# A change to a kernel

A Trainium2 kernel in Tile. Each change is traced through the code before it is run; then its result is given, and at the end why.

## The inputs

From the reference program:

~~~python
D_MODEL = 1024
BATCH = 1
SEQ = 512
DEPTH = 2
N_MIXERS = 2
N_A_LAYERS = (DEPTH + 1) // 2
N_B_LAYERS = DEPTH // 2
ATT_HEADS = 16
ATT_KV_HEADS = 4
HEAD_DIM = D_MODEL // ATT_HEADS
GROUP = ATT_HEADS // ATT_KV_HEADS
IDX_HEADS = 8
IDX_DIM = 64
TOPK_MAX = 256
Q_BLOCK = 128
ROPE_THETA = 10000.0
Q_COLS = ATT_HEADS * HEAD_DIM
KV_COLS = ATT_KV_HEADS * HEAD_DIM
IQ_COLS = IDX_HEADS * IDX_DIM
IK_COLS = IDX_DIM
IW_COLS = IDX_HEADS
IN_COLS = Q_COLS + 2 * KV_COLS + IQ_COLS + IK_COLS + IW_COLS
RWKV_HEAD = 64
RWKV_HEADS = D_MODEL // RWKV_HEAD
DECAY_LORA = 64
ICL_LORA = 64
GATE_LORA = 160
LNX_EPS = 64e-5
D_FF = 4 * D_MODEL
NORM_EPS = 1e-6
DEPTH_2 = 1
MIX_WIDTH = D_MODEL
CONV_WIDTH = MIX_WIDTH // 2
CONV_GROUPS = 8
CONV_K = 3
MLSTM_HEADS = 4
MLSTM_V_DIM = (MIX_WIDTH - CONV_WIDTH) // MLSTM_HEADS
MLSTM_QK_DIM = MLSTM_V_DIM // 2
CHUNK = 128
D_FF_2 = 2816
FFN_RESIDUAL_SCALE = 0.5
EPS = 1e-6
NEG_INF = -1e30
W_IN_COLS = sum(IN_SIZES)
def setup_inputs(seed=0):
    out = dict(first_inputs(seed))
    for name, value in second_inputs(seed + 1).items():
        if name != "x":
            out[name + "_2"] = value
    return out
def setup_inputs(seed=0):
    import zlib
    import numpy as np
    out = dict(_drawn_inputs(seed))
    spreads = {}
    factors = {'rwkv_w1': 6.418,
     'rwkv_w2': 6.699,
     'rwkv_lnx_w': 4.32,
     'rwkv_lnx_b': 3.651,
     'conv_b_2': 4.972,
     'gate_i_bias_2': 8.0,
     'mlstm_norm_2': 3.249,
     'norm_ffn2_post_2': 3.633}
    for name, (base, spread) in spreads.items():
        noise = np.random.default_rng([zlib.crc32(name.encode()), seed]).standard_normal(out[name].shape)
        drawn = base * np.exp(spread * noise) if base else spread * noise
        out[name] = __import__('jax').numpy.asarray(drawn.astype(out[name].dtype))
    for name, factor in factors.items():
        out[name] = (out[name] * factor).astype(out[name].dtype)
    return out
~~~

## The kernel

This version passes the check below. Parts that the changes do not touch are left out, as marked.

~~~python
from contextlib import ExitStack
import concourse.bass as bass
import concourse.tile as tile
from concourse import mybir
from concourse._compat import with_exitstack
F32 = mybir.dt.float32
F32R = mybir.dt.float32r
AF = mybir.ActivationFunctionType
OP = mybir.AluOpType
PSUM = bass.MemoryType.PSUM
D = 1024
T = 512
# ... lines 13 to 35 left out
def on(k, f):
    return lambda i: f() if i == k else None
class Unit:
    def __init__(self, w, at, per):
        self.w, self.at, self.per = w, at, per
# ... lines 41 to 47 left out
class Weights:
    def __init__(self, k, raw, split, items, groups, raws, bufs):
        self.k, self.nc, self.raw, self.split = k, k.nc, raw, split
        self.raws, self.bufs = raws, bufs
# ... lines 52 to 59 left out
        for n in groups:
            first = len(self.units)
            at = {}
# ... lines 63 to 72 left out
        self.tiles, self.parts, self.free = {}, {}, set()
    def fetch(self, upto):
        while self.fetched < min(upto, len(self.units)):
            ap, n = self.units[self.fetched][:2]
            t = self.raw.tile([128, 1024], F32, name="wraw")
            self.nc.sync.dma_start(t[:, :n], ap)
            self.tiles[self.fetched] = t
            self.fetched += 1
    def first(self):
        self.fetched = 2
        for u in range(2):
            self.tiles[u] = self.raw.tile([128, 1024], F32, name="wraw")
        def fetch(h):
            for u in range(2):
                ap, n = self.units[u][:2]
                s = slice(h * n // 2, (h + 1) * n // 2)
                self.nc.sync.dma_start(self.tiles[u][:, s], ap[:, s])
        return fetch
    def split_one(self):
        u, h = self.halves[self.done]
        self.fetch(u + 1)
        _, _, f, at, per = self.units[u]
        hi = self.split.tile([128, 512], F32R, name="whi")
# ... lines 96 to 119 left out
    def get(self):
        _, _, _, at, per = self.units[self.taken]
        self.taken += 1
        return Unit(self, at, per)
class Kernel:
    def __init__(self, ctx, tc, aps, out):
# ... lines 126 to 129 left out
        self.xp = ctx.enter_context(tc.tile_pool(name="xp", bufs=1))
# ... lines 131 to 167 left out
        st = ExitStack()
        self.xgp = st.enter_context(tc.tile_pool(name="xgp", bufs=1, side="right"))
        raw = st.enter_context(tc.tile_pool(name="wraw", bufs=3, side="right"))
        split = st.enter_context(tc.tile_pool(name="wsplit", bufs=6, side="right"))
# ... lines 172 to 178 left out
        self.xg = [None] * NB
# ... lines 180 to 190 left out
    def sq(self, m, x):
# ... lines 192 to 198 left out
    def rsqrt4(self, s, scale, eps=EPS):
        nc = self.nc
        v, y, t = (self.small.tile([128, 4], F32, name=n) for n in ("sv", "sy", "stt"))
        nc.vector.tensor_scalar(v, s, scale, eps, op0=OP.mult, op1=OP.add)
# ... lines 203 to 219 left out
    def stats_in_two(self, out=None, scale=1.0):
        nc = self.nc
        rs = self.rs if out is None else out
        ps = self.stp.tile([128, T], F32, name="st")
# ... lines 224 to 226 left out
        y = self.rsqrt4(ps[:, 0:4], 1.0 / D)
        if scale != 1.0:
            nc.vector.tensor_scalar(y, y, scale, None, op0=OP.mult)
        self.rsT = y
        yield
        pb = self.stp.tile([128, T], F32, name="st")
# ... lines 233 to 236 left out
    def mm3(self, ps, w, x, start, stop):
        nc = self.nc
        nc.tensor.matmul(ps, w[0], x[0], start=start, stop=False)
        nc.tensor.matmul(ps, w[0], x[1], start=False, stop=False)
        nc.tensor.matmul(ps, w[1], x[0], start=False, stop=stop)
    def product(self, xs, cols=128, n=1, pool=None, hook=None):
        pool = pool or self.mmp
        cols = [cols] * n if isinstance(cols, int) else cols
        ws = [self.w.get() for _ in cols]
        ps = [pool.tile([128, T], F32, name="mm") for _ in cols]
        K = len(xs)
        self.w.ahead()
        for k in range(K):
            for p, w, c in zip(ps, ws, cols):
                self.mm3(p[:c], w(k * c, c), xs[k], k == 0, k == K - 1)
                if (k + 1) * c % w.per == 0:
                    w.release(k * c // w.per)
            if k == (K - 1) // 2:
                self.w.ahead()
            if hook:
                hook(k)
        return ps
    def mlp(self, nxt, nff=32, G=8):
        nc, tc = self.nc, self.tc
        with ExitStack() as st:
            self.mmp = st.enter_context(tc.tile_pool(name="mm_m", bufs=6, space=PSUM))
            self.stp = st.enter_context(tc.tile_pool(name="st_m", bufs=1, space=PSUM))
# ... lines 264 to 266 left out
            xg = self.xg
            for g in range(nff // G):
                us = []
                f = 0
                while f < G:
                    n = 2 if (g == 0 and f == 0) else 1
                    ps = self.product(xg, n=n, hook=self.stats_beside if n == 2 else None)
                    for p in ps:
# ... lines 275 to 278 left out
                        nc.vector.scalar_tensor_tensor(t, p, 0.0, self.rs, op0=OP.max, op1=OP.mult)
                        nc.scalar.activation(u, t, AF.Square)
                        nc.scalar.activation(hi, t, AF.Square)
                        nc.vector.tensor_sub(lo, u, hi.bitcast(F32))
                        us.append((hi, lo))
                    f += n
                last = g == nff // G - 1
                if last and self.xg_pool:
                    self.xg_st.close()
# ... lines 288 to 290 left out
                for m in range(NB):
                    p, = self.product(us)
# ... lines 293 to 295 left out
    def final(self, nxt):
        nc, tc = self.nc, self.tc
        with ExitStack() as st:
            self.stp = st.enter_context(tc.tile_pool(name="st_f", bufs=1, space=PSUM))
# ... lines 300 to 303 left out
            for m in range(NB):
                nc.vector.scalar_tensor_tensor(self.x[m], self.x[m], self.v("final_norm", m), rs,
                                               op0=OP.mult, op1=OP.mult)
                blk(m)
    def squares_only(self):
        def block(m):
            self.sq(m, self.x[m])
        return block
    def post(self, h, g, scale, nxt, pool):
# ... lines 313 to 315 left out
        self.stats(rs, scale)
        blk = nxt() if nxt else lambda m: nc.sync.dma_start(self.out[:, m, :], self.x[m])
        for m in range(NB):
            (nc.gpsimd if m % 3 == 1 else nc.vector).tensor_mul(h[m], h[m], rs)
            nc.vector.scalar_tensor_tensor(self.x[m], h[m], self.v(g, m), self.x[m], op0=OP.mult, op1=OP.add)
# ... lines 321 to 323 left out
    def swiglu(self, g, nxt, groups=(8, 8, 6)):
        nc, tc = self.nc, self.tc
        with ExitStack() as st:
            self.mmp = st.enter_context(tc.tile_pool(name="mm_s", bufs=6, space=PSUM))
            self.stp = st.enter_context(tc.tile_pool(name="st_s", bufs=1, space=PSUM))
# ... lines 329 to 333 left out
            xg = self.xg
            def unit(pg, pu):
# ... lines 336 to 345 left out
                us.append((hi, lo))
            for gi, G in enumerate(groups):
                us = []
                if gi == 0:
                    pg, pu, p2 = self.product(xg, n=3, hook=lambda k: self.stats_beside(k, at=(7, 8)))
                    p3, = self.product(xg, hook=lambda k: self.stats_beside(k, lambda: unit(pg, pu), (8, 1)))
                    unit(p2, p3)
                while len(us) < G:
                    unit(*self.product(xg), *self.product(xg))
                last = gi == len(groups) - 1
                for m in range(NB):
                    p, = self.product(us)
# ... lines 358 to 361 left out
                    if last:
                        self.sq(m, h[m])
            self.post(h, g, 0.5, nxt, tp)
    def dsa(self, nxt):
        nc, tc = self.nc, self.tc
        ident = self.c("ident")
        out = ExitStack()
        ap = out.enter_context(tc.tile_pool(name="a_1", bufs=1))
        wp = out.enter_context(tc.tile_pool(name="a_w", bufs=6))
        tp = out.enter_context(tc.tile_pool(name="a_t", bufs=2))
        xg = self.xg
        Q = [ap.tile([128, T], F32R, name=f"q{i}") for i in range(16)]
        kk = [(ap.tile([128, T], F32R, name=f"kh{n}"), ap.tile([128, T], F32R, name=f"kl{n}")) for n in range(4)]
        V = [ap.tile([128, 4, 4, 128], F32R, name=f"v{i}") for i in range(2)]
        for v in V:
# ... lines 377 to 384 left out
        ps_st = ExitStack()
        self.mmp = ps_st.enter_context(tc.tile_pool(name="mm_a", bufs=2, space=PSUM))
        psS = ps_st.enter_context(tc.tile_pool(name="ps_s", bufs=2, space=PSUM))
        psO = ps_st.enter_context(tc.tile_pool(name="ps_o", bufs=2, space=PSUM))
        st_st = ExitStack()
        self.stp = st_st.enter_context(tc.tile_pool(name="st_a", bufs=2, space=PSUM))
        def work():
            return wp.tile([128, T], F32, name="e")
# ... lines 393 to 432 left out
        def index_weights():
            pw = psS.tile([128, T], F32, name="mm")
            for t in range(4):
                nc.tensor.transpose(pw[:, t * 32:(t + 1) * 32], wi[:, t * 128:(t + 1) * 128], ident[:32, :32])
            for t in range(4):
                nc.vector.tensor_scalar(wn[:, t], pw[:, t * 32:t * 32 + 8], self.rsT[:, t:t + 1],
                                        8 ** -0.5 * 64 ** -0.5, op0=OP.mult, op1=OP.mult)
        def index_scores(h):
            for t in (1, 2, 3):
                n = 128 * (t + 1)
                p = psS.tile([128, T], F32, name="mm")
# ... lines 444 to 447 left out
                if h == 0:
                    nc.vector.tensor_scalar(isc[t], rel[:, :n], w, None, op0=OP.mult)
                else:
                    nc.vector.scalar_tensor_tensor(isc[t], rel[:, :n], w, isc[t], op0=OP.mult, op1=OP.add)
# ... lines 452 to 454 left out
                yield
        def top_k():
            m8 = [None] + [tp.tile([128, 8], F32, name=f"m8{t}", bufs=1) for t in (1, 2, 3)]
            for _ in range(16):
                for t in (1, 2, 3):
                    nc.vector.max(m8[t], isc[t])
                yield
                for t in (1, 2, 3):
                    nc.vector.match_replace(isc[t], m8[t], isc[t], TAKEN)
                    yield
            for t in (1, 2, 3):
                nc.vector.tensor_scalar(isc[t], isc[t], 0.5 * TAKEN, -BIG, op0=OP.is_gt, op1=OP.mult)
        P, po = {}, {}
        def begin(h, t):
            n = 128 * (t + 1)
            p = psS.tile([128, T], F32, name="mm")
# ... lines 471 to 473 left out
            st = wp.tile([128, 4], F32, name="pst")
            nc.vector.tensor_tensor_reduce(e[:, :n], p[:, :n], bias[t], -0.125, -TAKEN, op0=OP.add, op1=OP.min,
                                           accum_out=st[:, 0:1])
            P[h, t] = (e, st)
        def exponentials(h, t):
            n = 128 * (t + 1)
            e, st = P[h, t]
            nc.scalar.activation(e[:, :n], e[:, :n], AF.Exp, bias=st[:, 0:1], scale=-1.0, accum_out=st[:, 1:2])
        def normalise(h, t):
            n = 128 * (t + 1)
            e, st = P[h, t]
            nc.vector.reciprocal(st[:, 2:3], st[:, 1:2])
            nc.gpsimd.tensor_mul(e[:, :n], e[:, :n], st[:, 2:3].to_broadcast([128, n]))
        def turn(h, t):
            e, _ = P.pop((h, t))
# ... lines 489 to 495 left out
        def values(h, c):
            j, half = divmod(h, 2)
# ... lines 498 to 502 left out
            self.mm3(p[:, c * 128:], [v[:, c, n] for v in V], x, half == 0 and c == 0, half == 1 and c == 3)
            if half == 1 and c == 3:
                nc.scalar.copy(Q[2 * j], po[j])
                nc.vector.tensor_sub(Q[2 * j + 1], po.pop(j), Q[2 * j].bitcast(F32))
        def attention():
            items = [(h, t) for h in range(16) for t in range(4)]
            n = len(items)
            for i in range(n + 10):
# ... lines 511 to 520 left out
                yield
# ... lines 522 to 524 left out
        def index():
            for h in range(8):
                yield from index_scores(h)
        gi, gt, ga = index(), top_k(), attention()
        ps = self.product(xg, (72, 128), hook=self.stats_beside)
        nc.vector.tensor_mul(C, C, self.rs)
        nc.vector.tensor_mul(S, S, self.rs)
        st_st.close()
        psT = ps_st.enter_context(tc.tile_pool(name="ps_t", bufs=2, space=PSUM))
        wi = work()[0:32]
        nc.gpsimd.memset(wi, 0.0)
        nc.scalar.copy(wi[0:8], ps[0][64:72])
        beside = {(i, k): [] for i in range(1, 18) for k in range(8)}
        def run(i, k):
            for f in beside.pop((i, k)):
# ... lines 540 to 549 left out
        for i in range(24):
            at = 20 + i // 6 * 8 + i % 6
            beside[at // 8, at % 8].append(lambda: step(gi))
# ... lines 553 to 556 left out
        stage(0, lambda r: stack_k(r, 0, *ki, nc.vector), ps[0], nc.vector, 64)
        stage(0, lambda r: stack_q(r, 8, 9, nc.vector), ps[1], nc.vector)
        for i in range(1, 4):
            p, = self.product(xg, hook=lambda k: run(i, k))
            stage(i, lambda r, i=i: stack_q(r, 8 + 2 * i, 9 + 2 * i, nc.vector), p, nc.vector)
        wv = [self.w.get(), self.w.get()]
        for t in range(4):
            p = self.mmp.tile([128, T], F32, name="mm")
            tok = slice(t * 128, (t + 1) * 128)
            self.w.ahead()
            for k in range(NB):
                w = wv[k // 4]((k % 4) * 256, 256)
                x = xg[k]
# ... lines 570 to 577 left out
            for half in range(2):
                hi, lo = (v[:, t, half::2, half * 64:(half + 1) * 64] for v in V)
                nc.scalar.activation(hi, src[:, half::2], AF.Copy, scale=self.rsT[:, t:t + 1])
                nc.vector.scalar_tensor_tensor(lo, src[:, half::2], self.rsT[:, t:t + 1], hi.bitcast(F32),
                                               op0=OP.mult, op1=OP.subtract)
        for i in range(6, 8):
            p, = self.product(xg, hook=lambda k: run(i, k))
            stage(i, lambda r, i=i: [stack_k(r, h, *kk[2 * i - 12 + h], nc.gpsimd) for h in range(2)], p, nc.gpsimd)
        for i in range(8, 16):
            p, = self.product(xg, hook=lambda k: run(i, k))
# ... lines 588 to 594 left out
        ps = self.product(o, n=2, hook=lambda k: step(ga, 8 if k < 6 else 2))
        self.sqp, self.sqn = wp, "e"
        blk = nxt() if nxt else None
        for m in range(NB):
            p = ps[m] if m < 2 else self.product(o, pool=psS)[0]
# ... lines 600 to 602 left out
        self.sqn = "sq"
        ps_st.close()
        out.close()
    def mixer(self, nxt):
        nc, tc = self.nc, self.tc
        ident = self.c("ident")
        out = ExitStack()
        yp = out.enter_context(tc.tile_pool(name="c_y", bufs=1))
        xg = self.xg
# ... lines 612 to 615 left out
        proj = ExitStack()
        mp = proj.enter_context(tc.tile_pool(name="c_m", bufs=1))
        tp = proj.enter_context(tc.tile_pool(name="c_t", bufs=2))
        dp = proj.enter_context(tc.tile_pool(name="c_d", bufs=1, space=bass.MemoryType.DRAM))
        Q = [mp.tile([128, T], F32R, name=f"q{i}") for i in range(4)]
        V = mp.tile([128, 4, 4, 129], F32, name="V")
        nc.gpsimd.memset(V[:, :, :, 128:129], 1.0)
        o = [mp.tile([128, T], F32, name=f"o{j}") for j in range(4)]
        hn = [mp.tile([128, 4, 128], F32, name=f"hn{h}") for h in range(4)]
        s2 = mp.tile([128, 16], F32, name="s2")
        ps_st = ExitStack()
        self.mmp = ps_st.enter_context(tc.tile_pool(name="mm_c", bufs=4, space=PSUM))
        with tc.tile_pool(name="st_c", bufs=2, space=PSUM) as self.stp:
# ... lines 629 to 636 stand in the diff
        rows = (slice(0, 4), slice(32, 36))
        z, e = (gp.tile([100, T], F32, name=n) for n in "ze")
        li, lf, one, zero, F, rm = (gp.tile([R, T], F32, name=n) for n in ("li", "lf", "one", "zero", "F", "rm"))
        for t, v in ((one, 1.0), (zero, 0.0), (F, 0.0), (rm, 0.0)):
            nc.gpsimd.memset(t, v)
        aT, eT = (mp.tile([128, 4, R], F32, name=n) for n in ("aT", "eT"))
        rmd = dp.tile([2, 4, T], F32, name="rmd")
        bias = self.v("gate_bias")
        def gates():
            nc.vector.tensor_mul(z, ps[0][:100], rs[:100])
            nc.vector.tensor_scalar(z[64:100], z[64:100], bias[64:100], None, op0=OP.add)
            nc.scalar.activation(e[64:100], z[64:100], AF.Abs)
            nc.scalar.activation(e[64:100], e[64:100], AF.Exp, scale=-1.0)
            nc.scalar.activation(e[64:100], e[64:100], AF.Ln, bias=1.0)
            nc.vector.tensor_scalar(li, z[0:R], bias[0:R], None, op0=OP.add)
        def running():
            nc.vector.scalar_tensor_tensor(lf, z[64:100], 0.0, e[64:100], op0=OP.min, op1=OP.subtract)
            for r, st in zip(rows, (1, -1)):
                nc.vector.tensor_tensor_scan(F[r, ::st], one[r], lf[r, ::st], 0.0, op0=OP.mult, op1=OP.add)
            nc.vector.tensor_sub(li, li, F)
            for r, st in zip(rows, (1, -1)):
                nc.vector.tensor_tensor_scan(rm[r, ::st], zero[r], li[r, ::st], TAKEN, op0=OP.add, op1=OP.max)
            for d in range(2):
                nc.sync.dma_start(rmd[d], rm[rows[d]])
            nc.vector.tensor_add(lf, F, rm)
            nc.scalar.activation(lf, lf, AF.Exp, scale=-1.0)
        def gate_columns():
            for src, dst in ((li, aT), (lf, eT)):
                p = psS.tile([128, T], F32, name="pS")
                for c in range(4):
                    nc.tensor.transpose(p[:, c * R:(c + 1) * R], src[:, c * 128:(c + 1) * 128], ident[:R, :R])
                nc.vector.tensor_copy(dst.rearrange("p c r -> p (c r)"), p[:, :4 * R])
        def plain(p):
            r = tp.tile([128, T], F32, name="r")
            nc.vector.tensor_mul(r, p, rs)
            return r
        def put_q(p, b):
            r = plain(p)
            nc.scalar.copy(Q[2 * b][0:64], r[0:64])
            nc.scalar.copy(Q[2 * b + 1][64:128], r[64:128])
            nc.vector.tensor_sub(Q[2 * b][64:128], r[0:64], Q[2 * b][0:64].bitcast(F32))
            nc.vector.tensor_sub(Q[2 * b + 1][0:64], r[64:128], Q[2 * b + 1][64:128].bitcast(F32))
        def put_k(p, b):
            r = plain(p)
            for half in range(2):
                hi, lo = kk[2 * b + half]
                s, o = slice(half * 64, half * 64 + 64), slice(64 - half * 64, 128 - half * 64)
                nc.scalar.copy(hi[s], r[s])
# ... lines 685 to 701 stand in the diff
                    w = wv[k // 4]((k % 4) * 256, 256)
                    for i, (a, b) in enumerate(((0, 0), (1, 0), (0, 1))):
                        nc.tensor.matmul(p[:, :256], xg[k][a][:, tok], w[b], start=k == 0 and i == 0,
                                         stop=k == NB - 1 and i == 2)
                    if t == 3 and k % 2 == 1:
# ... lines 707 to 714 stand in the diff
        def fetch(h):
            rb[h] = wp.tile([128, 2, T], F32, name="rb", bufs=2)
            for d in range(2):
                nc.sync.dma_start(rb[h][:, d], rmd[d, h:h + 1].to_broadcast([128, T]))
        def diagonal(h):
            dg[h] = wp.tile([128, 2, 4, 128], F32, name="dg")
            for d, m in ((0, "triT"), (1, "tri")):
                nc.vector.tensor_tensor(dg[h][:, d], rb[h][:, d].rearrange("p (c t) -> p c t", c=4),
                                        self.c(m)[:, None, :].to_broadcast([128, 4, 128]), op=OP.subtract)
        def weigh(h, c):
# ... lines 725 to 731 stand in the diff
                nc.scalar.activation(w[:, :n], rb[h][:, 1, :n], AF.Exp, bias=col[1], scale=-1.0)
            nc.scalar.activation(w[:, n:n + 128], dg[h][:, 1, c], AF.Exp, bias=col[1], scale=-1.0)
            nc.scalar.activation(w[:, n + 128:n + 256], dg[h][:, 0, c], AF.Exp, bias=col[0], scale=-1.0)
            if c < 3:
                nc.scalar.activation(w[:, n + 256:], rb[h][:, 0, n + 128:], AF.Exp, bias=col[0], scale=-1.0)
            nc.vector.scalar_tensor_tensor(w[:, :n + 128], p[:, :n + 128], 0.125, w[:, :n + 128],
                                           op0=OP.mult, op1=OP.mult)
            nc.vector.scalar_tensor_tensor(w[:, n + 128:], p[:, n:], 0.125, w[:, n + 128:], op0=OP.mult, op1=OP.mult)
            P[h, c] = w
        def sums(h, t):
            u, i = divmod(t, 2)
            if i == 0:
                pn[h, u] = psN.tile([128, 2, 2, 256], F32, name="pN")
            for d in range(2):
                cs = range(t + 1) if d == 0 else range(t, 4)
                for c in cs:
                    at = 128 * (t + 1 - d)
                    nc.tensor.matmul(pn[h, u][:, i, d, :129], P[h, c][:, at:at + 128], V[:, c, h],
                                     start=c == cs[0], stop=c == cs[-1])
        def outputs(h, u):
            p = pn.pop((h, u))
            den = wp.tile([128, 2, 2], F32, name="den", bufs=2)
            nc.vector.tensor_copy(den, p[:, :, :, 128])
            nc.vector.scalar_tensor_tensor(den, den, -1.0, den, op0=OP.mult, op1=OP.max)
            for d in range(2):
                nc.vector.tensor_max(den[:, :, d], den[:, :, d], eT[:, 2 * u:2 * u + 2, 32 * d + h])
            nc.vector.reciprocal(den, den)
            for i in range(2):
                t = 2 * u + i
                nc.scalar.activation(hn[h][:, t], p[:, i, 0, :128], AF.Copy, scale=den[:, i, 0:1])
                nc.vector.scalar_tensor_tensor(hn[h][:, t], p[:, i, 1, :128], den[:, i, 1:2], hn[h][:, t],
                                               op0=OP.mult, op1=OP.add)
            for i in range(2):
                t = 2 * u + i
# ... lines 766 to 785 stand in the diff
            for j in range(4):
                nc.scalar.activation(o[j], o[j], AF.Sigmoid)
            for h in range(4):
                nc.vector.tensor_mul(hn[h], hn[h], r[:, 4 * h:4 * h + 4, None].to_broadcast([128, 4, 128]))
            yield
            for h in range(4):
                p = psS.tile([128, T], F32, name="pS")
                for t in range(4):
                    nc.tensor.transpose(p[:, t * 128:(t + 1) * 128], hn[h][:, t], ident)
                v = tp.tile([128, T], F32, name="r")
                nc.vector.scalar_tensor_tensor(v, p, self.v("mlstm_norm", h), o[h], op0=OP.mult, op1=OP.mult)
# ... lines 797 to 799 left out
                yield
# ... lines 801 to 804 left out
        def conv(j):
            pc, = self.product(xg, hook=beside)
            cg = tp.tile([128, T], F32, name="cg", bufs=1)
            nc.vector.tensor_mul(cg, pc, rs)
            ph, = self.product(xg, hook=beside)
# ... lines 810 to 814 left out
            pb, = self.product(xg, hook=beside)
            nc.vector.tensor_scalar(v, u, cw[1], self.v("conv_b", j), op0=OP.mult, op1=OP.add)
            nc.vector.scalar_tensor_tensor(v[:, 1:], u[:, :-1], cw[0], v[:, 1:], op0=OP.mult, op1=OP.add)
            nc.vector.scalar_tensor_tensor(v[:, :-1], u[:, 1:], cw[2], v[:, :-1], op0=OP.mult, op1=OP.add)
# ... lines 819 to 822 left out
        fetch(0)
        conv(0)
        conv(1)
        for j in range(4):
            p, = self.product(xg, hook=beside)
            nc.vector.tensor_mul(o[j], p, rs)
        conv(2)
        conv(3)
# ... lines 831 to 839 stand in the diff
            h = [hp.tile([128, T], F32, name=f"h{m}") for m in range(NB)]
            for m in range(NB):
                p, = self.product(y)
# ... lines 843 to 848 stand in the diff
        out = ExitStack()
        dp = out.enter_context(tc.tile_pool(name="b_d", bufs=1, space=bass.MemoryType.DRAM))
        d = {}
        d["KR"] = dp.tile([8, 128, 2, 8, 64], F32, name="KRD")
        d["BK"] = dp.tile([8, 128, 8, 128], F32, name="BKD")
        d["T"] = dp.tile([8, 2, 64, 8, 64], F32, name="TD")
        d["V"] = dp.tile([8, 64, 2, 8, 64], F32, name="VD")
        d["bonus"] = dp.tile([4, 128, D], F32, name="BD")
# ... lines 857 to 861 left out
        out.close()
    def rsqrt(self, v, n):
# ... lines 864 to 867 left out
        nc.vector.scalar_tensor_tensor(t, y, -0.5, v, op0=OP.mult, op1=OP.mult)
        nc.vector.tensor_mul(t, t, y)
        nc.vector.scalar_tensor_tensor(y, t, 1.5, y, op0=OP.add, op1=OP.mult)
        return y
    def keys_values(self, d, EC):
# ... lines 873 to 875 left out
        LO, HI = slice(0, 64), slice(64, 128)
        st = ExitStack()
        xp = st.enter_context(tc.tile_pool(name="b_x", bufs=1))
        sums = xp.tile([128, 4, 2, 8], F32, name="sums")
# ... lines 880 to 883 left out
        r_st = ExitStack()
# ... lines 885 to 887 left out
        def inputs(c, slot):
            xs, fs = [], []
            def start(*ms):
                for m in ms:
# ... lines 892 to 894 left out
                    nc.scalar.activation(f, self.xt[m][:, :T], AF.Copy, scale=self.v("mu", 8 * c + m))
                    nc.vector.scalar_tensor_tensor(f, self.x[m], self.omu[:, 8 * c + m:8 * c + m + 1], f,
                                                   op0=OP.mult, op1=OP.add)
# ... lines 898 to 914 left out
        k_st = ExitStack()
# ... lines 916 to 923 left out
        nc.vector.tensor_scalar(half0, self.vec[:, VCOL["w0"]:VCOL["w0"] + 16], 0.5, None, op0=OP.mult)
        nc.vector.tensor_scalar(omka, self.vec[:, VCOL["k_a"]:VCOL["k_a"] + NB], -1.0, 1.0, op0=OP.mult, op1=OP.add)
        xk, xk_two, xk_rest = inputs(1, 8)
        with ExitStack() as s1:
            self.mmp = s1.enter_context(tc.tile_pool(name="mm_l", bufs=5, space=PSUM))
            self.stp = s1.enter_context(tc.tile_pool(name="st_b", bufs=2, space=PSUM))
            tp = s1.enter_context(tc.tile_pool(name="b_l", bufs=2))
            rs = self.rs
            def to_h():
                for m in range(NB):
                    nc.vector.scalar_tensor_tensor(self.x[m], self.x[m], self.v("mixer_norm1", m), rs,
                                                   op0=OP.mult, op1=OP.mult)
# ... lines 936 to 961 left out
            xg = self.xg
            pg = self.product(xg, (128, 128, 64), hook=lambda k: self.stats_beside(k, to_h))
            second(w2, "rwkv_w2", LO, HI)
            ps = self.product(xg, (128, 128), hook=on(3, lambda: second(a2, "rwkv_a2", HI, LO)))
            ss = []
            for p in ps:
# ... lines 968 to 981 left out
        p_st = ExitStack()
        self.mmp = p_st.enter_context(tc.tile_pool(name="mm_k", bufs=3, space=PSUM))
        psl = p_st.enter_context(tc.tile_pool(name="ps_l", bufs=2, space=PSUM))
        psk = p_st.enter_context(tc.tile_pool(name="ps_k", bufs=2, space=PSUM))
        psn = p_st.enter_context(tc.tile_pool(name="ps_n", bufs=1, space=PSUM))
# ... lines 987 to 997 left out
        def before_key(m):
# ... lines 999 to 1008 left out
            for t, p, i in ((sg, pw, 0), (a, pa, 8)):
                nc.scalar.activation(t, p, AF.Tanh, bias=half0[:, i + m:i + m + 1], scale=0.5)
                nc.vector.tensor_scalar(t, t, 0.5, 0.5, op0=OP.mult, op1=OP.add)
            cs = E[m][:, 1:]
            nc.vector.tensor_tensor_scan(cs, keep, sg, 0.0, op0=OP.mult, op1=OP.add)
            nc.gpsimd.memset(E[m][:, 0:1], 1.0)
            nc.scalar.activation(Ei, cs, AF.Exp, scale=LOGD)
            nc.scalar.activation(cs, cs, AF.Exp, scale=-LOGD)
            nc.gpsimd.tensor_copy(ECm[:, :, m], E[m][:, 64::64])
            nc.vector.tensor_scalar(kf[m], a, self.v("k_a", m), omka[:, m:m + 1], op0=OP.mult, op1=OP.add)
            nc.gpsimd.tensor_mul(a, a, Ei)
            cur[m] = a, Ei
        def key(m, p):
            aE, Ei = cur.pop(m)
# ... lines 1023 to 1026 left out
            ku = work()
            nc.scalar.activation(ku, p, AF.Copy, scale=self.v("k_k", m))
            sq = work()
            nc.scalar.activation(sq, ku, AF.Square)
            nc.vector.tensor_mul(kf[m], kf[m], p)
            nc.vector.tensor_mul(BK[:, :, 0:64], c8(ku), c8(aE))
            nc.gpsimd.tensor_mul(K, c8(ku), c8(E[m][:, :T]))
            nc.gpsimd.tensor_copy(K[:, :, 0:1], c8(ku)[:, :, 0:1])
            nc.gpsimd.tensor_mul(BK[:, :, 64:128], c8(kf[m]), c8(Ei))
            raws[m] = K, BK, sq
        def squares(m):
            sq = raws[m][2]
            if m % 2 == 0:
                norms[m // 2] = psn.tile([128, 16], F32, name="pn")
            pn = norms[m // 2][:, 8 * (m % 2):]
            for c in range(4):
                nc.tensor.matmul(pn[:, 2 * c:2 * c + 2], sq[:, c * 128:(c + 1) * 128], bo2, start=True, stop=True)
            if m % 2 == 1:
                v = self.small.tile([128, 16], F32, name="v16")
                nc.vector.tensor_scalar(v, norms.pop(m // 2), 1e-24, None, op0=OP.max)
                y = self.rsqrt(v, 16)
                norms["y", m // 2] = y
        def spread(j):
            y = norms.pop(("y", j))
# ... lines 1051 to 1053 left out
        def normalise(j):
            ps = []
            for t in norms.pop(("b", j)):
                pb = psk.tile([128, T], F32, name="pk")
                for c in range(4):
                    nc.tensor.transpose(pb[:, c * 128:(c + 1) * 128], t[:, c * 128:(c + 1) * 128], ident)
                ps.append(pb)
            for i, pb in enumerate(ps):
                K, BK, _ = raws[2 * j + i]
# ... lines 1063 to 1067 left out
        def lower(m):
            K, BK, _ = raws.pop(m)
            p = psk.tile([128, 8, 64], F32, name="pk")
# ... lines 1071 to 1073 left out
            b, i = divmod(m, 4)
# ... lines 1075 to 1081 left out
        def inverse(b, e):
# ... lines 1083 to 1089 left out
            for j in range(31):
# ... lines 1091 to 1094 left out
                yield
# ... lines 1096 to 1099 left out
            yield
        def merge(b):
# ... lines 1102 to 1107 left out
            yield
            for h in range(2):
                pw = psW.tile([128, 16, 32], F32, name="pW")
                for i in range(16):
# ... lines 1112 to 1114 left out
                    if i % 4 == 3:
                        yield
# ... lines 1117 to 1119 left out
                yield
                px = psW.tile([128, 16, 32], F32, name="pW")
                for i in range(16):
# ... lines 1123 to 1125 left out
                    if i % 4 == 3:
                        yield
                for k in (0, 64):
                    nc.scalar.copy(TT[k:k + 32, 16 * h:16 * h + 16, 32:64], px[k:k + 32])
                yield
# ... lines 1131 to 1144 left out
        def bonus_sums(m, p):
            rk = rks.pop(m)
            for c in range(4):
                nc.tensor.matmul(p[:, 2 * c:2 * c + 2], rk[:, c * 128:(c + 1) * 128], rkw[:, m], start=True, stop=True)
            nc.scalar.copy(sums[:, :, :, m], p[:, 0:8].rearrange("p (c h) -> p c h", c=4))
        def at(i):
# ... lines 1151 to 1169 left out
            if i >= NB + 2:
                mid.append(lambda: bonus_sums(i - NB - 2, psk.tile([128, T], F32, name="pk")))
# ... lines 1172 to 1177 left out
        def blocks(xs, base, use, mid, between, last):
            ps = self.product(xs, n=2, hook=on(3, mid))
            for f in between[0]:
                f()
            use(0, ps[0])
            for f in between[1]:
                f()
            use(1, ps[1])
            for m in range(2, NB):
                mid, end = at(base + m)
                p, = self.product(xs, hook=on(3, lambda: [f() for f in mid]))
# ... lines 1189 to 1197 left out
        mid, end = at(NB)
# ... lines 1199 to 1202 left out
        bonus_sums(NB - 2, psk.tile([128, T], F32, name="pk"))
        p_st.close()
        r_st.close()
        v_st = ExitStack()
        psV = v_st.enter_context(tc.tile_pool(name="ps_v", bufs=6, space=PSUM))
        psW = v_st.enter_context(tc.tile_pool(name="ps_w", bufs=2, space=PSUM))
# ... lines 1209 to 1211 left out
        def merges():
            yield from merge(0)
            yield from merge(1)
        def centre(f, ps):
            vs = [vp.tile([128, 4, 2, 64], F32, name="vraw", bufs=4) for _ in ps]
            for raw, p in zip(vs, ps):
                nc.scalar.copy(raw.rearrange("p m h d -> p (m h d)"), p)
            yield
            for t, raw in enumerate(vs):
                mean = vp.tile([128, 4, 2], F32, name="mean")
                nc.vector.tensor_reduce(mean, raw, axis=mybir.AxisListType.X, op=OP.add)
                nc.vector.tensor_scalar(mean, mean, 1.0 / 64, None, op0=OP.mult)
# ... lines 1224 to 1226 left out
                for u in range(2):
                    nc.sync.dma_start(d["V"][2 * t + u][:, :, 4 * f:4 * f + 4].rearrange("p h m d -> p h (m d)"),
                                      vc[64 * u:64 * u + 64].rearrange("p h m d -> p h (m d)"))
                s = sums[:, t, :, 4 * f:4 * f + 4].rearrange("p h m -> p m h")[:, :, :, None]
# ... lines 1231 to 1234 left out
                yield
# ... lines 1236 to 1240 left out
        for f in range(2):
            ps = [psV.tile([128, T], F32, name="pv") for _ in range(4)]
            for k in range(NB):
# ... lines 1244 to 1247 left out
                for t in range(4):
                    x = [q[:, t * 128:(t + 1) * 128] for q in xv[k]]
                    nc.tensor.matmul(ps[t], x[0], wk[0], start=k == 0, stop=False)
                    nc.tensor.matmul(ps[t], x[1], wk[0], start=False, stop=False)
                    nc.tensor.matmul(ps[t], x[0], wk[1], start=False, stop=k == NB - 1)
# ... lines 1253 to 1263 left out
            ce = centre(f, ps)
# ... lines 1265 to 1279 left out
        v_st.close()
        k_st.close()
        st.close()
    def recurrence(self, d, EC, nxt):
        nc, tc = self.nc, self.tc
        ident = self.c("ident")
        LO, HI = slice(0, 64), slice(64, 128)
        HALF = (LO, HI)
        G = range(2)
        st = ExitStack()
        p1_st = ExitStack()
# ... lines 1291 to 1293 left out
        psr = ExitStack()
        psG = psr.enter_context(tc.tile_pool(name="ps_G", bufs=2, space=PSUM))
        psC = psr.enter_context(tc.tile_pool(name="ps_C", bufs=4, space=PSUM))
# ... lines 1297 to 1314 left out
        def fetch(c):
            KL[c] = p2.tile([128, 2, 2, 8, 64], F32, name="KL")
            for hd, s in enumerate(HALF):
                nc.sync.dma_start(KL[c][LO, :, hd].rearrange("p i m t -> p i (m t)"),
                                  d["KR"][c, s].rearrange("p i m t -> p i (m t)"))
            SV[c], UV[c] = (p2.tile([128, 2, 8, 64], F32, name=n) for n in ("SV", "UV"))
            for t in (SV[c], UV[c]):
                nc.sync.dma_start(t[HI], d["V"][c])
            TT[c] = TTs[c % 2]
            nc.sync.dma_start(TT[c][LO].rearrange("p h m t -> p h (m t)"), d["T"][c].rearrange("h p m t -> p h (m t)"))
        def local(c):
            KR, BK = src.pop(c)
            LM[c] = LMs[c % 2]
            BN[c] = p2.tile([128, 2, 8, 64], F32, name="BN")
            for m in range(0, 8, 2):
# ... lines 1330 to 1339 left out
                yield
        def outputs(t, fast=False):
            y = Yn.pop(t)
            z = p2.tile([128, 8, 2, 64], F32, name="z", bufs=1)
            bt = p2.tile([128, D], F32, name="bt", bufs=1)
            nc.sync.dma_start(bt, d["bonus"][t])
            yield
            nc.scalar.activation(z.rearrange("p m h d -> p (m h d)"), y.rearrange("p h m d -> p (h m d)"), AF.Square)
            v = self.small.tile([128, 16], F32, name="v16")
            nc.vector.tensor_reduce(v, z.rearrange("p m h d -> p (m h) d"), axis=mybir.AxisListType.X, op=OP.add)
            nc.vector.tensor_scalar(v, v, 1.0 / 64, 64e-5, op0=OP.mult, op1=OP.add)
            r = self.rsqrt(v, 16)
            yield
            nc.vector.tensor_mul(z.rearrange("p m h d -> p h m d"), y, r.rearrange("p (h m) -> p h m", h=2)[:, :, :, None]
                                 .to_broadcast([128, 2, 8, 64]))
            zf = z.rearrange("p m h d -> p (m h d)")
            e = nc.vector if fast else nc.gpsimd
            e.tensor_mul(zf, zf, lnw)
            e.tensor_add(zf, zf, bt)
            if not fast:
                yield
                yield
                yield
            q = slice(t * 128, (t + 1) * 128)
            for f in range(2):
                p = psC.tile([128, 4, 128], F32, name="mm")
                for i in range(4):
                    nc.tensor.transpose(p[:, i], zf[:, (4 * f + i) * 128:(4 * f + i + 1) * 128], ident)
                for i in range(4):
                    m = 4 * f + i
                    ot = p2.tile([128, 128], F32, name="ot")
                    nc.vector.tensor_mul(ot, p[:, i], self.x[m][:, q])
                    nc.scalar.copy(o[m][0][:, q], ot)
                    nc.vector.tensor_sub(o[m][1][:, q], ot, o[m][0][:, q].bitcast(F32))
                    if t == 3:
                        nc.gpsimd.dma_start(self.x[m], self.x_kept[m])
                yield
        fetch_local(0)
        fetch(0)
# ... lines 1379 to 1388 left out
        loc, outs, at = iter(()), [], 0
        for c in range(8):
            if c < 7:
                fetch(c + 1)
# ... lines 1393 to 1395 left out
            sv, uv, kl, bn, lm = SV.pop(c), UV.pop(c), KL.pop(c), BN.pop(c), LM.pop(c)
# ... lines 1397 to 1399 left out
            def group():
                return psC.tile([128, 8, 64], F32, name="mm")[LO]
# ... lines 1402 to 1432 left out
            if c % 2 == 1:
                for g in outs:
                    step(g, 100)
                outs = [outputs(c // 2, c == 7)]
        gens = outs
        p1_st.close()
        self.xg_st = ExitStack()
# ... lines 1440 to 1444 left out
        ps = [psC.tile([128, T], F32, name="mm") for _ in range(3)]
        def part(m, s, last):
            for k in range(NB):
                self.mm3(ps[m][:, s], ws[m](k * 128, 128), [a[:, s] for a in o[k]], k == 0, k == NB - 1)
# ... lines 1449 to 1456 left out
        with tc.tile_pool(name="sq_o", bufs=2) as self.sqp:
            self.mmp = psC
            for m in range(NB):
                if m < 3:
                    part(m, slice(256, 512), True)
                    self.w.ahead()
                    p = ps[m]
                else:
                    p, = self.product(o)
# ... lines 1466 to 1468 left out
        psr.close()
        st.close()
# ... lines 1471 to 1509 left out
def first_and_second_block(ctx, tc, aps, out, phases="M0"):
# ... lines 1511 to 1530 left out
    with tc.tile_pool(name="sq0", bufs=2) as k.sqp:
# ... lines 1532 to 1552 left out
    main.close()
def _layout(inputs):
# ... lines 1555 to 1605 left out
    def unit_list(w):
        return [unit(w[:, i:i + 128]) for i in range(0, w.shape[1], 128)]
    def pairs(us):
        return np.ascontiguousarray(np.stack([np.concatenate(us[i:i + 2], 1) for i in range(0, len(us) - 1, 2)]))
    def pairs_all(us):
        return np.ascontiguousarray(np.stack([np.concatenate(us[i:i + 2], 1) for i in range(0, len(us), 2)]))
    q, k, v, qi, kiwi = (w[:, i:j] for i, j in ((0, 1024), (1024, 1280), (1280, 1536), (1536, 2048), (2048, 2120)))
    us = unit_list(qi)
    a["dsa_0"] = np.ascontiguousarray(np.concatenate([unit(kiwi), us[0]], 1))
    vu = unit(v)
    us = (us[1:] + [vu[:, :1024], vu[:, 1024:]] + unit_list(k) + unit_list(q[:, perm])
          + unit_list(f["dsa_w_o"][0][perm]))
    a["dsa_1"] = pairs(us)
    a["dsa_2"] = np.ascontiguousarray(us[-1])
# ... lines 1620 to 1633 left out
    a["rwkv_1"] = pairs_all(unit_list(rkv[1]) + unit_list(rkv[0])
                            + [u[:, i:i + 1024] for u in vu for i in range(0, 4096, 1024)]
                            + [g2[:128], g2[128:]] + unit_list(f["rwkv_w_o"][0]))
    a["lnx_w"], a["lnx_b"] = (np.ascontiguousarray(f[f"rwkv_{n}"]) for n in ("lnx_w", "lnx_b"))
    w = f["w_mix_in_2"][0]
    bg, cg, hc, q, k, v, o, ig, fg = np.split(w, np.cumsum([512, 512, 512, 256, 256, 512, 512, 8]), axis=1)
    gates = np.zeros((D, 100), np.float32)
    for d in range(2):
        gates[:, 32 * d:32 * d + 4] = ig[:, 4 * d:4 * d + 4]
# ... lines 1643 to 1653 stand in the diff
        a[f"up{i}"] = cols(f["mlp_w_up"][i])
        d = f["mlp_w_down"][i]
        a[f"down{i}"] = np.concatenate([cols(d[g * 1024:(g + 1) * 1024]) for g in range(4)])
    for i in (1, 2):
        w = f[f"w_ffn{i}_in_2"][0]
        b = blocks(w).reshape(8, 2, 22, 128, 128)
        a[f"ffn{i}_in"] = np.ascontiguousarray(b.transpose(2, 3, 1, 0, 4).reshape(22, 128, 2048))
# ... lines 1661 to 1683 left out
~~~

## The check

Each version is built for the chip and then run in the instruction-level simulator with its race detector on. The run must end, and the outputs must be finite and agree with the reference within bounds. A version can fail by a data race, a semaphore race, a deadlock, NaN or inf, wrong values, a read of memory that it has not written, or a refusal by the build. The simulator fills memory that was never written with NaN and refuses most reads of bytes that still belong to an earlier tile. Tile gives a tile its slot at its first write; tiles of one tag take their slots in the order in which the code first writes them, while other ready work may be reordered; a deadlock over slots is found when the kernel is built. The race detector takes semaphore waits and drains, with what follows from them, as order. Queue order serves between TensorE's matmuls and transposes, except in the row-tile case below; on another engine it does not order a compute instruction's write after an earlier compute instruction's read, whatever the distance. It also counts as data races, when nothing orders them, two engines on one PSUM bank and 32-partition quadrant, reads included; two matmuls from different row tiles of one tiling mode into one bank and quadrant; and two Pool instructions in which different Q7 cores both read or both write the same 16 partitions, the cores being counted from each operand's start partition. A wait on an engine's compute instruction covers its earlier compute instructions. Most reads of SBUF or PSUM bytes last written under another tensor's name are refused, padding included.

## Change 1, to the kernel above

~~~diff
--- before.py
+++ after.py
@@ -629,8 +629,9 @@
             ps = self.product(xg, (100, 128, 128), hook=lambda k: self.stats_beside(k, at=(7, 8)))
             pk, = self.product(xg, hook=lambda k: self.stats_beside(k, at=(8, 1)))
         rs, rsT = self.rs, self.rsT
-        psS = ps_st.enter_context(tc.tile_pool(name="ps_s", bufs=2, space=PSUM))
-        psN = ps_st.enter_context(tc.tile_pool(name="ps_n", bufs=1, space=PSUM))
+        pss = ExitStack()
+        psS = pss.enter_context(tc.tile_pool(name="ps_s", bufs=2, space=PSUM))
+        psN = pss.enter_context(tc.tile_pool(name="ps_n", bufs=1, space=PSUM))
         g_st = ExitStack()
         gp = g_st.enter_context(tc.tile_pool(name="c_g", bufs=1))
         R = 36
@@ -685,17 +686,11 @@
                 nc.scalar.copy(hi[o], r[s])
                 nc.vector.tensor_sub(lo[s], r[s], hi[s].bitcast(F32))
                 nc.gpsimd.tensor_copy(lo[o], lo[s])
-        gates()
-        for b in range(2):
-            put_q(ps[1 + b], b)
-        running()
-        put_k(pk, 0)
-        p, = self.product(xg)
-        put_k(p, 1)
+        due = [gates, lambda: put_q(ps[1], 0), lambda: put_q(ps[2], 1), running, lambda: put_k(pk, 0)]
         for g in range(2):
             wv = [self.w.get(), self.w.get()]
             for t in range(4):
-                p = self.mmp.tile([128, T], F32, name="mm")
+                p = psS.tile([128, T], F32, name="pS")
                 tok = slice(t * 128, (t + 1) * 128)
                 self.w.ahead()
                 for k in range(NB):
@@ -707,8 +702,10 @@
                         wv[k // 4].release(k % 4 // 2)
                 nc.scalar.activation(V[:, t, 2 * g:2 * g + 2, :128], p[:, :256].rearrange("p (h d) -> p h d", h=2),
                                      AF.Copy, scale=rsT[:, t:t + 1])
-            if g == 0:
-                gate_columns()
+                if due:
+                    due.pop(0)()
+        p, = self.product(xg, hook=on(2, gate_columns))
+        put_k(p, 1)
         g_st.close()
         wp = proj.enter_context(tc.tile_pool(name="c_w", bufs=1))
         rb, dg, P, pn = {}, {}, {}, {}
@@ -725,7 +722,7 @@
             p = psS.tile([128, T], F32, name="pS")
             for i in range(2):
                 nc.tensor.matmul(p, kk[h][i][:, c * 128:(c + 1) * 128], Q[h], start=i == 0, stop=i == 1)
-            w = wp.tile([128, 640], F32, name="w", bufs=8)
+            w = wp.tile([128, 640], F32, name="w", bufs=9)
             col = [aT[:, c, 32 * d + h:32 * d + h + 1] for d in range(2)]
             n = 128 * c
             if c:
@@ -766,20 +763,20 @@
                 sq = wp.tile([128, 128], F32, name="sqh")
                 nc.scalar.activation(sq, hn[h][:, t], AF.Square, accum_out=s2[:, 4 * h + t:4 * h + t + 1])
         def mlstm():
-            for h in range(5):
-                if h < 4:
-                    diagonal(h)
-                for c in range(4):
-                    if h < 4:
-                        weigh(h, c)
-                        if c == 1 and h < 3:
-                            fetch(h + 1)
-                        yield
-                    if h:
-                        sums(h - 1, c)
-                        yield
-                        if c % 2:
-                            outputs(h - 1, c // 2)
+            for i in range(23):
+                h, c = divmod(i, 4)
+                if i < 16:
+                    if c == 0:
+                        diagonal(h)
+                    weigh(h, c)
+                    if c == 1 and h < 3:
+                        fetch(h + 1)
+                    yield
+                if 5 <= i < 21:
+                    sums(*divmod(i - 5, 4))
+                    yield
+                if i >= 7 and i % 2:
+                    outputs((i - 7) // 4, (i - 7) % 4 // 2)
             v = self.small.tile([128, 16], F32, name="v16")
             nc.vector.tensor_scalar(v, s2, 1.0 / 128, EPS, op0=OP.mult, op1=OP.add)
             r = self.rsqrt(v, 16)
@@ -831,9 +828,8 @@
         for _ in gen:
             pass
         proj.close()
-        ps_st.close()
+        pss.close()
         with ExitStack() as st:
-            self.mmp = st.enter_context(tc.tile_pool(name="mm_c2", bufs=4, space=PSUM))
             self.stp = st.enter_context(tc.tile_pool(name="st_c2", bufs=1, space=PSUM))
             hp = st.enter_context(tc.tile_pool(name="c_h", bufs=1))
             self.sqp = st.enter_context(tc.tile_pool(name="sq_c", bufs=2))
@@ -843,6 +839,7 @@
                 nc.scalar.copy(h[m], p)
                 self.sq(m, h[m])
             self.post(h, "mix_post", 1.0, nxt, hp)
+        ps_st.close()
         out.close()
     def rwkv(self, nxt):
         nc, tc = self.nc, self.tc
@@ -1643,11 +1640,12 @@
         gates[:, 64 + 32 * d:68 + 32 * d] = fg[:, 4 * d:4 * d + 4]
     qu = unit_list(q)
     a["mix_0"] = np.ascontiguousarray(np.concatenate([unit(gates), qu[0]], 1))
-    us = qu[1:] + unit_list(k)
+    ku = unit_list(k)
+    us = [qu[1], ku[0]]
     for u in (unit(v[:, :256]), unit(v[:, 256:])):
         us += [u[:, :1024], u[:, 1024:]]
     conv = list(zip(unit_list(cg), unit_list(hc), unit_list(bg)))
-    us += [*conv[0], *conv[1], *unit_list(o), *conv[2], *conv[3], *unit_list(f["w_mix_out_2"][0])]
+    us += [ku[1], *conv[0], *conv[1], *unit_list(o), *conv[2], *conv[3], *unit_list(f["w_mix_out_2"][0])]
     a["mix_1"] = pairs(us)
     a["mix_2"] = np.ascontiguousarray(us[-1])
     for i in range(2):
~~~

### Trace

1. Diff, hunk by hunk.
 - a: `psS` (2 banks) and `psN` move from `ps_st` into a new stack `pss`.
 - b: gates, `put_q`, `running` and `put_k(pk, 0)` become the list `due`. The V tiles move from tag "mm" to "pS".
 - c: `due` is popped after each V evacuation. The second key product comes after V, with `gate_columns` hooked at k == 2.
 - d: "w" goes from 8 to 9 slots.
 - e: the `mlstm` loop becomes a skewed one of 23 trips. It touches P, pn, dg, rb and den.
 - f: `pss.close()` replaces `ps_st.close()`, and `mm_c2` goes.
 - g: `ps_st.close()` moves after `post`.
 - h: the second key unit moves behind the four V units in `mix_1`.

2. PSUM space. "mm_c" has 4 slots of [128, 512] fp32, which is 4 banks. "st_c" had 2 banks and its `with` has ended. `psS` takes 2. A `pN` tile is 2·2·256·4 = 4096 bytes, so 2 banks at bufs=1. The sum is 8, exactly all banks. Later `pss` gives back 4 and "st_c2" takes 1, for a total of 5. Closing runs pss, then st_c2, then ps_st, which is last-in first-out. `self.mmp` still names "mm_c" during `self.product(y)`, and its pool is open until after `self.post`.

3. Weights. Gets in code order are gates, q0, q1 (first product), k0 (`pk`), then per g two V units, then k1, then conv. The layout gives `mix_0` = gates, q0. Then come `[qu[1], ku[0]]`, four V halves, `ku[1]` and `conv[0]`. The two orders agree. Before, seven units stood ahead of conv (1 + 2 + 4); now 2 + 4 + 1, again seven, so the pairing and `mix_2` keep their parity. Every moved unit is 1024 columns wide. The bodies of `ahead` and `release` are left out, but V still follows an ordinary product and is followed by one.

4. The five deferred calls run in 8 V trips: g0 t0 gates, t1 q0, t2 q1, t3 `running`, g1 t0 `put_k(pk, 0)`; later trips find `due` empty. The lambdas read `ps` and `pk`, and no printed line between rebinds either; the loop rebinds `p`, which none of the lambdas uses. Could the "mm" tag jam, with four tiles held by `ps[0..2]` and `pk`? V no longer asks for "mm". The next "mm" request is the k1 product, whose slot is that of `ps[0]`, read by `gates` alone, whose inputs `rs` and `bias` come earlier. That wait ends.

5. `psS` slots during V. Trip 0 takes slot 0 and trip 1 slot 1; trip 2 waits for trip 0's `AF.Copy` evacuation, which needs only the matmuls and `rsT`. `gate_columns` then takes the next two tiles, behind the last two V evacuations. It reads `li` and `lf`, finished by `running` at g0 t3. Its transposes stand amid the k1 accumulation but in another bank, so the k1 group's has_written bits survive: the Trainium skill's PSUM page confines a first_mm clear to the bank of the output. `g_st.close()` comes after `gate_columns`, so `li` and `lf` still exist.

6. "w" slots, 9. `weigh` happens on trips 0 to 15 and `sums(h, t)` on trip 4h+t+5. `sums(0, 0)` at trip 5 uses `range(0, 4)` in direction 1, so it needs P[0, 0..3], weighed on trips 0 to 3. `sums(0, 3)` at trip 8 is the last reader of P[0, *]. At trip 8 `weigh(2, 0)` comes first: live are P[0, *] 4, P[1, *] 4, and the new one, 9 in all. Eight would not have covered it in code order; nine do. Trip 9 reuses the slot of P[0, 0], whose last reader stands on trip 8. Trip 12 writes P[3, 0] into the slot of P[0, 3], also free. The last, `sums(3, 3)`, is on trip 20.

7. pn, one slot. Trip 5 opens pn[0, 0] with `sums(0, 0)`; trip 6 adds `sums(0, 1)`. On trip 7 `sums(0, 2)` opens pn[0, 1], and only after it is `outputs(0, 0)` written, the reader that frees the slot. Is this a deadlock? The first matmul of `sums(0, 2)` waits for pn[0, 0] to be released, hence for `outputs(0, 0)`. That reads pn[0, 0], complete since trip 6, and `eT`, and writes `den` (2 slots), `hn`, `sqh` and `s2`. None of these depends on pn[0, 1].

8. A strict order on the engines could still make a ring. Between the yield after `sums(0, 2)` and `outputs(0, 0)`, other code such as `nc.vector.tensor_mul(cg, pc, rs)` may be traced, and it needs matmuls traced after the stalled sums. Yet, as the statement of the check puts it, other ready work may be reordered, and tiles of one tag take their slots in the order of their first writes. `outputs(0, 0)` is ready while the multiplication is not, and its tags "den" and "sqh" are written by `outputs` alone. So the reader can be placed first and the ring is not forced. Overlap is lost, not progress. The same shape returns at trips 9, 11 and so on through 19.

9. The indices. `outputs` runs on trips 7, 9, …, 21, as (0,0), (0,1), …, (3,1): eight calls. Each pops a key opened earlier: (3, 1) is opened on trip 19, filled on 19 and 20, popped on 21. On trip 9, `sums(1, 0)` uses key (1, 0), distinct from the key (0, 1) popped after it. Trip 22 does nothing. All 16 columns of `s2` are written before `rsqrt`.

10. Yields: 16 from `weigh` and 16 from `sums`, 32, as in the old loop. So the code that reaches `o[j]` with Sigmoid is no earlier in the hook sequence than before, and `o[j]`'s writes by `nc.vector.tensor_mul(o[j], p, rs)` precede it as before.

11. `rb` and `dg`. `fetch(h + 1)` at trip 4h+1 reuses rb[h-1]'s slot, last read at trip 4h-1. `diagonal(h)` at trip 4h takes the single dg slot after `weigh(h-1, 3)`. `fetch(0)` stays after the DMA writes of `rmd`.

12. Races. New on "pS" is the engine pair of TensorE with the ScalarE V copy, on a Tile slot with generated waits. In pn the two directions share a bank, but each group ends before the next starts; reads wait for the tile's matmuls, and a new tile waits for the release. The Pool copy `lo[o], lo[s]` keeps its own tiles.

13. SBUF grows by one "w" slot, 2560 bytes per partition. Several pools' tiles are in left-out lines, so the total cannot be formed; this stays a modest risk of refusal.

14. Weighing. Weight order, bank total, w lifetimes and indices all agree. The riskiest new access is the pn tile requested ahead of its predecessor's reader. It is closed by `p = pn.pop((h, u))`, whose inputs were finished one trip earlier, so the reader can be scheduled while TensorE waits. The forecast is a pass, with a slot deadlock at build and SBUF space as the residual risks.

Verdict before the run: it passes the check (chance of passing: 80 in 100).

### Result

The version deadlocked.

~~~text
DeadlockException: Deadlock detected!
Tile wraw_16580 (needed by I-16581, InstDMACopy from kernel.py::78) is waiting for a slot of tag 'wraw' (without tag= or offset=, a tile's tag is its name) of pool 'wraw' (bufs=3); all of that tag's slots are held by wraw_16359, wraw_16437, wraw_16500.
Tile whi_16496 (needed by I-16498, InstTensorCopy from kernel.py::100) is waiting for a slot of tag 'whi' (without tag= or offset=, a tile's tag is its name) of pool 'wsplit' (bufs=6); all of that tag's slots are held by whi_16292, whi_16316, whi_16355, whi_16382, whi_16433, whi_16456.
Tile pN_16482 (needed by I-16483, InstMatmult from kernel.py::746) is waiting for a slot of tag 'pN' (without tag= or offset=, a tile's tag is its name) of pool 'ps_n' (bufs=1); all of that tag's slots are held by pN_16389.
If the tiles on a line above must be live at the same time, raise bufs= for their tag or give some of them another tag.
  line 1678, in kernel: nc = _build(arrays, "A,M0,B,M1,F,S1,C,S2")
  line 1671, in _build: with _tile.TileContext(nc) as tc:
~~~

## Trying a fix

Steps 7 and 8 meet this wait but wrongly dismiss it. Line 746 needs `pN_16482` while `pN_16389` holds the only slot. By the recount, trip 9 of the new `mlstm` loop calls `sums(1, 0)`, which opens `pn[1, 0]`, then yields, and only afterwards traces `outputs(0, 1)`, the reader that frees `pn[0, 1]`. The blocked sums hold up TensorE, so the six `whi` tiles likely cannot be released; `whi_16496` (line 100) then waits, and likely the work queued behind it, `outputs` included. `wraw_16580` (line 78) follows. The other odd trips from 7 to 19 have the same slip. The reader is free of this wait if it precedes the next opening. A second `psN` buffer needs two more banks where eight are taken, so `outputs` moves ahead of `sums`.

~~~diff
--- before.py
+++ after.py
@@ -773,9 +773,9 @@
                         fetch(h + 1)
                     yield
+                if i >= 7 and i % 2:
+                    outputs((i - 7) // 4, (i - 7) % 4 // 2)
                 if 5 <= i < 21:
                     sums(*divmod(i - 5, 4))
                     yield
-                if i >= 7 and i % 2:
-                    outputs((i - 7) // 4, (i - 7) % 4 // 2)
             v = self.small.tile([128, 16], F32, name="v16")
             nc.vector.tensor_scalar(v, s2, 1.0 / 128, EPS, op0=OP.mult, op1=OP.add)
~~~

Trip 7 now drains `pn[0, 0]`, filled on trips 5 and 6, before `sums(0, 2)` opens `pn[0, 1]`; the same holds through trip 19, and trip 21 drains the last. The skew, nine "w" slots and 32 yields remain, and no bank or byte is added. `den` has two slots and each `outputs` uses one. The residual risk is a later fault that the build deadlock hid, such as a race in the moved V or `put_k` work. Chance of passing: 88 in 100.

The patched version passed the check.

The run confirms that writing `outputs` before the `sums` that opens the next "pN" tile ends the deadlock, so the patch cures the fault; it was not run on a chip. The links through TensorE, `whi` and the queued work rest on left-out lines and stay unproven; the try's "likely" marks only part of them. Only the deferral of `outputs` past the next `sums` is given up; the skew stays. The try says that steps 7 and 8 both dismiss the wait wrongly; step 7's order and its list of what `outputs(0, 0)` reads and writes hold, and the wrong dismissal is in step 8.

## Why change 1 failed

With one slot for the tag, the first write of the next tile waits for the last reader of the old one. A reader written after that write ends the wait only if nothing behind the wait holds the reader up as well. The statement of the check gives the rule that same-tag tiles are first written in code order; the message does not print what kept the reader from going first. Before the change, `outputs(h - 1, c // 2)` stood ahead of the next opening in `sums`, so one slot sufficed.

On a chip. The build stops while the instructions are being ordered, so no program exists and nothing reaches a chip.

The trace in hindsight. The forecast went wrong at step 8. Step 7 had found that the new pN tile precedes its predecessor's reader, and step 8 named the ring. It then closed it with "So the reader can be placed first and the ring is not forced." That took "other ready work may be reordered" as a guarantee that the reader would pass blocked work, and counted only "den" and "sqh" as tags that matter.

The printed code showed more. After `sums` comes `yield`, which by `hook=beside` likely returns to a running product; the body of `beside` is left out. Products call `self.w.ahead()` and `release`, and `split_one` takes slots of further tags. Comparing with the old loop would have shown the protection removed. Step 14 repeated the error in "the reader can be scheduled while TensorE waits".

Eight banks, nine live "w" tiles at trip 8 and 32 yields hold on a recount, and the patched version keeps them all. Step 13's space risk did not come true: the patched version keeps the ninth "w" slot and passed.

To carry over. When code is reordered around a tag of n slots, check whether the last reader of the tile n places earlier is still written before the first write of the new one. If a yield lies between, follow the slots of other tags that the interleaved work needs, and do not count on reordering to rescue the reader.
